# A change to a kernel

A Trainium2 kernel in Tile. Each change is traced through the code before it is run; then its result is given, and at the end why.

## The inputs

From the reference program:

~~~python
D_MODEL = 1024
BATCH = 1
SEQ = 256
DEPTH = 2
N_EVEN = (DEPTH + 1) // 2
N_ODD = DEPTH // 2
DN_ALPHA = (2.0 * DEPTH) ** 0.25
DN_BETA = (8.0 * DEPTH) ** -0.25
LN_EPS = 1e-5
NEG = -1e30
Q_BLOCK = 128
GM_WIDTH = D_MODEL // 2
GM_GROUPS = 4
GM_GROUP_DIM = GM_WIDTH // GM_GROUPS
GM_CHUNK = 128
MLA_HEADS = 8
MLA_NOPE = 64
MLA_ROPE = 32
MLA_V = 64
MLA_Q_RANK = D_MODEL // 4
MLA_KV_RANK = D_MODEL // 8
ROPE_BASE = 10000.0
AB_IN = 2 * GM_WIDTH + MLA_Q_RANK + MLA_KV_RANK + MLA_ROPE
AB_MIX = GM_WIDTH + MLA_HEADS * MLA_V
AB_SPLITS = (GM_WIDTH, 2 * GM_WIDTH, 2 * GM_WIDTH + MLA_Q_RANK,
             2 * GM_WIDTH + MLA_Q_RANK + MLA_KV_RANK)
NSA_HEADS = 16
NSA_GROUPS = 2
NSA_HPG = NSA_HEADS // NSA_GROUPS
NSA_DH = 64
NSA_CMP_LEN = 32
NSA_CMP_STRIDE = 16
NSA_CMP_HIDDEN = 256
NSA_SEL_LEN = 64
NSA_TOPK = 8
NSA_SEL_QBLOCK = 64
NSA_WINDOW = 512
NSA_BRANCHES = 3
NSA_KV = NSA_GROUPS * NSA_DH
C_MIX = NSA_HEADS * NSA_DH
NSA_FORCE = 1e4
MOE_GROUPS = 4
~~~

The reference program's inputs, by name, type and shape:

~~~text
x: float32 [1, 256, 1024]
positions: int32 [1, 256]
ab_w_in: float32 [1, 1024, 1440]
ab_gm_ln_g: float32 [1, 512]
ab_gm_ln_b: float32 [1, 512]
ab_gm_ws: float32 [1, 4, 128, 128]
ab_gm_bs: float32 [1, 4, 128]
ab_mla_q_norm: float32 [1, 256]
ab_mla_kv_norm: float32 [1, 128]
ab_mla_w_uq: float32 [1, 256, 768]
ab_mla_w_uk: float32 [1, 128, 512]
ab_mla_w_uv: float32 [1, 128, 512]
ab_w_o: float32 [1, 1024, 1024]
c_w_in: float32 [1, 1024, 1840]
c_cmp_pos: float32 [1, 2, 32, 64]
c_w_ck1: float32 [1, 2048, 256]
c_w_ck2: float32 [1, 256, 64]
c_w_cv1: float32 [1, 2048, 256]
c_w_cv2: float32 [1, 256, 64]
c_gate_b: float32 [1, 48]
c_w_o: float32 [1, 1024, 1024]
moe_w_rg: float32 [2, 1024, 4]
moe_b_rg: float32 [2, 4]
moe_w_re: float32 [2, 1024, 32]
moe_b_re: float32 [2, 32]
moe_w_gate: float32 [2, 32, 1024, 256]
moe_w_up: float32 [2, 32, 1024, 256]
moe_w_down: float32 [2, 32, 256, 1024]
ln1_g: float32 [2, 1024]
ln1_b: float32 [2, 1024]
ln2_g: float32 [2, 1024]
ln2_b: float32 [2, 1024]
~~~

## The kernel

This version passes the check below. Parts that the changes do not touch are left out, as marked.

~~~python
import math
from contextlib import ExitStack
from functools import partial
import numpy as np
import concourse.bass as bass
import concourse.tile as tile
from concourse import mybir
from concourse.masks import make_identity
F32 = mybir.dt.float32
F32R = mybir.dt.float32r
BF16 = mybir.dt.bfloat16
I32 = mybir.dt.int32
AF = mybir.ActivationFunctionType
ALU = mybir.AluOpType
AX = mybir.AxisListType.X
PSUM = bass.MemoryType.PSUM
SEQ, D = 256, 1024
ALPHA = float(4.0 ** 0.25)
EPS = 1e-5
NEG = -1e30
KC = D // 128
HEADS0, NOPE, ROPE = 8, 64, 32
SCALE0 = float((NOPE + ROPE) ** -0.5)
SCALE1 = 0.125
NBLK = 15
GELU_A = math.sqrt(0.044715)
GELU_B = math.sqrt(2.0 / math.pi)
NQ = 8
NR = 40
RING = 21
BUFS = (4, 4)
SM = (14, 5)
# ... lines 33 to 38 stand in the diff
         + [(f"WO{i}", 2048) for i in range(4)],
         [("KVC", 2048), ("NAT0", 1216), ("NAT1", 1472), ("KSW", 2048), ("CK0", 2048), ("CK1", 2048), ("CV0", 2048),
          ("CV1", 2048)] + [(f"Q{i}", 2048) for i in range(4)] + [(f"WO{i}", 2048) for i in range(4)])
ORDER = ("A0 P xTl P P A1 P V0 V1 U0 P U1 P xTh yTh P X P qT UQ UKV Z kT Y SG WO1 P yTl P P M M M WO3 P WO2 M  "
         "M M WO0 M M M P M M M P M P M P M M",
         "NAT1 P P NAT0 P KSW xTl xTh P P KVC P Q0 P P X Z P QA Y Q1 P P P CK0 CK1 CV1 CV0 Q2 P P QB Q3 M P M  "
         "M WO0 P M P M M WO2 M M P WO1 M WO3 M M P M M P M M M M M")
WARM = (4, 0)
W1 = (7, 0)
AUTO = (6, 7)
PV = (1,)
WP = ()
POOL = ((1, 3), (9, 10))
PLAN = dict(p=[-4.8, 1.9, 5.2, 7.3, 10.0, 15.9, 18.9, 24.2, 28.5, 36.3, 40.5, 46.0], spl=2.6, pq=0.65,
            nat=8.5, blk=[6.0, 15.5], cmp=[15.1, 17.1], key=10.2,
            net=[20.0, 20.4, 22.1, 22.5, 24.6, 25.1, 26.5], qe=2.4,
            cm=[[29.1, 30.3, 31.3, 32.3], [54.8, 55.7, 55.8, 58.4]],
            b=[22.2, 28.0, 35.7, 43.1, 50.6, 57.9, 63.5, 73.7], s=[-1.7, 0.0, 1.5], hi=1.1, ex=1.1, we=2.3,
# ... lines 57 to 71 stand in the diff
        for n in range(NBLK):
# ... lines 73 to 78 stand in the diff
    c[:, C_FRQ] = np.tile(freq, 8)
    for r in (0, 64):
        c[r:r + 32, C_FRQ + 1] = 0.25
        c[r:r + 32, C_FRQ + 2] = math.pi / 2
        c[r:r + 64, C_FRQ + 3] = 1.0
        c[r + 32:r + 48, C_FRQ + 3] = -1.0
    mask = np.where(p[:, None] >= p[None, :], 0.0, NEG)
    return c, np.concatenate([p[:, None] < p[None, :], mask], 1).astype(np.float32)
class Ring:
    def __init__(self, pool, nc, size):
        self.pool, self.nc = pool, nc
        self.items, self.tiles, self.at = [], {}, 0
        self.places = list(range(size))
    def add(self, key, src=None, cols=2048, dtype=F32):
        self.items.append((key, src, cols, dtype))
    def pump(self, upto=None):
        while self.at < len(self.items) and self.places and (upto is None or self.at < upto):
            key, src, cols, dtype = self.items[self.at]
            place = self.places.pop(0)
            t = self.pool.tile([128, 2048], dtype, name=f"ring{self.at}", tag=f"ring{place}", bufs=1)
# ... lines 99 to 104 left out
    def renew(self, key, dtype):
        place = self.tiles[key][1]
        self.renewed = getattr(self, "renewed", 0) + 1
        t = self.pool.tile([128, 2048], dtype, name=f"renewed{self.renewed}", tag=f"ring{place}", bufs=1)
        self.tiles[key] = (t, place)
    def free(self, *keys):
        self.places += [self.tiles[key][1] for key in keys]
        self.pump()
def trunk(ctx, tc, a, out):
    nc = tc.nc
    consts = ctx.enter_context(tc.tile_pool(name="consts", bufs=1))
    ringp = ctx.enter_context(tc.tile_pool(name="ring", bufs=1))
    work = ctx.enter_context(tc.tile_pool(name="work", bufs=1))
    psum = ctx.enter_context(tc.tile_pool(name="psum", bufs=1, space=PSUM))
    V, S, G, T = nc.vector, nc.scalar, nc.gpsimd, nc.tensor
    cnt = [0]
    def nm(p):
        cnt[0] += 1
        return f"{p}_{cnt[0]}"
    def w4(dt=F32):
        return work.tile([128, 1024], dt, name=nm("w4"), tag="w4", bufs=2)
    def p2(dt=F32):
        return work.tile([128, 512], dt, name=nm("p2"), tag="p2", bufs=BUFS[0])
# ... lines 128 to 131 left out
    def sm(n):
        size = 18 if n <= 18 else 64
        return work.tile([128, size], F32, name=nm("sm"), tag=f"s{size}", bufs={18: SM[0], 64: SM[1]}[size])[:, :n]
    def k1(dt=F32):
        return work.tile([128, 256], dt, name=nm("k1"), tag="k1", bufs=BUFS[1])
    def ps(tag):
        bufs = {"A": 2, "S": 2, "T": 2, "O": 1, "C": 1}[tag]
        return psum.tile([128, 512], F32, name=nm("ps" + tag), tag=tag, bufs=bufs)
    def mm(o, lhsT, rhs, start, stop):
        T.matmul(o, lhsT, rhs, start=start, stop=stop, skip_group_check=True)
    x = consts.tile([128, 2, D], F32, name="x")
    cst = consts.tile([128, C_END], F32, name="cst")
    tri = k1()
    posi = k1(I32)[:, 0:128]
# ... lines 146 to 150 left out
    ring = Ring(ringp, nc, RING)
    m0, m1, moe = a["m0"], a["m1"], a["moe"]
    pairs = [0, 0]
    def add(layer, names):
        slots = {n: (i, c) for i, (n, c) in enumerate(SLOTS[layer])}
        pre = 0
        for e in names.split():
# ... lines 158 to 165 left out
            elif e in slots:
                i, c = slots[e]
# ... lines 168 to 170 left out
        add_moe(layer, pre, 12 * len(QUADS[layer]))
        ring.add(("R", layer))
    def add_moe(l, lo, hi):
        for i in range(lo, hi):
            q = QUADS[l][i // 12]
            ring.add((l, q, i % 12), moe[l, q, i % 12])
    for l in range(2):
        add(l, ORDER[l])
    def load_router(l):
        wr[0] = work.tile([128, KC, NR], F32, name=f"wr{l}", tag="wr", bufs=1)
        nc.sync.dma_start(wr[0], a["wr"][l].rearrange("p (k n) -> p k n", k=KC))
    def first_loads():
# ... lines 183 to 189 left out
        dma(cst, a["cst"])
# ... lines 191 to 197 left out
    ident = consts.tile([128, 128], F32, name="ident")
# ... lines 199 to 207 left out
    def first_constants():
        make_identity(nc, ident)
        V.tensor_copy(idb, ident)
    def more_constants():
# ... lines 212 to 216 left out
        V.tensor_scalar(aident, ident, ALPHA, None, op0=ALU.mult)
        V.tensor_copy(maskb, tri[:, 128:256])
        V.tensor_copy(trib, tri[:, 0:128])
    def bcast_rows(o, row, n):
        for i in range(n):
            mm(o[:, i * 128:(i + 1) * 128], ident[:, row + i:row + i + 1].to_broadcast([128, 128]), vec, i == 0, True)
    def rsqrt(v, eps, scale=None):
        n = v.shape[-1]
        t, r = sm(n), sm(n)
        if scale is None:
            V.tensor_scalar(t, v, eps, None, op0=ALU.add)
        else:
            V.tensor_scalar(t, v, scale, eps, op0=ALU.mult, op1=ALU.add)
        G.tensor_tensor(r, t, mhalf[:, :n], op=ALU.pow)
        return r
    HALF = [slice(0, 512), slice(512, 1024)]
    turns = [0]
    def split(src, n, small=False, sub=None):
        if small:
            w = []
            turns[0] += 1
            for h in range(n // 512):
                w.append([quarter(small - 1, turns[0] % 2 * 2 + i) for i in range(2)] if h else (p2(F32R), p2(F32R)))
                evac_split(*w[h], src[:, HALF[h]])
# ... lines 241 to 244 left out
        S.activation(hi, src, AF.Copy)
        (sub or V).tensor_tensor(lo, src, hi.bitcast(F32), op=ALU.subtract)
        return key, (hi, lo)
    def evac_split(hi, lo, src):
        S.activation(hi, src, AF.Copy)
        V.tensor_tensor(lo, src, hi.bitcast(F32), op=ALU.subtract)
# ... lines 251 to 254 left out
    def transpose_x(h, l, t, f):
        p = ps("T")
        for i in range(4):
            k = 4 * f + i
            T.transpose(p[:, i * 128:(i + 1) * 128], x[:, t, k * 128:(k + 1) * 128], ident)
        sl = (slice(None), slice(4 * f, 4 * f + 4), slice(t * 128, (t + 1) * 128))
        p = p.rearrange("p (k n) -> p k n", k=4)
        S.activation(h[sl], p, AF.Copy)
        return lambda: V.tensor_tensor(l[sl], p, h[sl].bitcast(F32), op=ALU.subtract)
    def warm(n, tag="T"):
        if n == 0:
            return
        p = ps(tag)
# ... lines 268 to 272 left out
    class Fill:
# ... lines 274 to 283 left out
        def rest(self):
# ... lines 285 to 287 left out
    class Splits:
# ... lines 289 to 294 left out
        def ahead(self):
            if self.at < len(self.parts):
                key, c0, n, last = self.parts[self.at]
                self.ready.append(split(ring.get(key)[:, c0:c0 + n], n, self.layer + 1 if self.at in self.small else 0, G if self.at in self.pool else V))
                if last:
                    ring.free(key)
# ... lines 301 to 306 left out
        def done(self):
            key = self.out.pop(0)
            if key is not None:
                ring.free(key)
    def gelu2(o, src, n, shape=None):
        b, c = p2()[:, :n], p2()[:, :n]
        S.activation(b, src, AF.Square, scale=GELU_A)
        V.scalar_tensor_tensor(c, b, 1.0, src, op0=ALU.add, op1=ALU.mult)
        S.activation(b, c, AF.Tanh, scale=GELU_B)
# ... lines 316 to 319 left out
    def stats(src, st=None):
        if st is None:
            st = sm(12).rearrange("p (h s) -> p h s", h=2)
            for h in range(2):
                V.bn_stats(st[:, h], src[h])
        mv = sm(2)
        V.bn_aggr(mv, st)
        return mv[:, 0:1], rsqrt(mv[:, 1:2], EPS)
    def gain_bias(l):
        o = ring.get(("R", l))
        for i in range(4):
            p = ps("T")
            bcast_rows(p, 32 * l + 16 + 4 * i, 4)
            S.activation(o[:, 512 * i:512 * i + 512], p, AF.Copy)
        return o[:, 0:1024], o[:, 1024:2048]
    def router_prep(l):
        w = wr[0]
        g, b = [col[:, P_LN + 16 * l + 8 * j:P_LN + 16 * l + 8 * j + 8, None].to_broadcast([128, KC, NR]) for j in range(2)]
        t = p2()
        wb, sums = t[:, 0:KC * NR].rearrange("p (k n) -> p k n", k=KC), t[:, KC * NR:(KC + 2) * NR]
        G.tensor_tensor(wb, w, b, op=ALU.mult)
        G.tensor_tensor(w, w, g, op=ALU.mult)
        for i, v in enumerate((wb, w)):
            V.tensor_reduce(sums[:, i * NR:(i + 1) * NR], v.rearrange("p k n -> p n k"), axis=AX, op=ALU.add)
        p = ps("C")
        mm(p[:, 0:2 * NR], oneh.to_broadcast([128, 128]), sums, True, False)
        mm(p[:, 0:NR], ident[:, V_RB + l:V_RB + l + 1].to_broadcast([128, 128]), vec[:, 0:NR], False, True)
        r = work.tile([128, 2, NR], F32, name=nm("rb"), tag="rb", bufs=2)
# ... lines 348 to 354 left out
    def project(l):
        acc = [[ps("A"), ps("A")], [ps("S"), ps("S")]]
        ks = WO_ORDER[l]
        ws = Splits([((f"WO{k // 2}", l), k % 2 * 1024, 1024, k ^ 1 in ks[:j]) for j, k in enumerate(ks)], 1, SMALL, layer=l)
        ys = [y_parts(l, k) for k in range(KC)]
        held = []
        def products(t, i):
            k = ks[i]
            if i == 0:
                for h in range(2):
                    mm(acc[t][h], aident, x[:, t, HALF[h]], True, False)
            y = [part[:, t * 128:(t + 1) * 128] for part in ys[k]]
            for h in range(2):
                w = held[i][h] if i in SMALL else [part[:, HALF[h]] for part in held[i]]
                mm3(acc[t][h], y, w, False, i == KC - 1)
# ... lines 370 to 376 left out
        return acc, step, products
    def close_mixer(l, rb, acc, step, products):
        nn, nm_ = [], []
        def raw(t):
            for h in range(2):
                S.activation(x[:, t, HALF[h]], acc[t][h], AF.Copy)
            return x[:, t], *stats(acc[t])
        def affine(h, of):
            p = ps("T")
            bcast_rows(p, 32 * l + 8 * of + 4 * h, 4)
            for t in range(2):
                xs = x[:, t, HALF[h]]
                V.tensor_tensor(xs, xs, p, op=(ALU.mult, ALU.add)[of])
        affines = [partial(affine, h, of) for h in range(2) for of in range(2)]
        def normalise(t):
            n, mean, r = nn[t]
            nmr = sm(1)
            V.scalar_tensor_tensor(nmr, mean, -1.0, r, op0=ALU.mult, op1=ALU.mult)
            nm_.append(nmr)
            for h in range(2):
                S.activation(n[:, HALF[h]], n[:, HALF[h]], AF.Identity, bias=nmr, scale=r)
        def scaled(t, o):
            r, nmr = nn[t][2], nm_[t]
            lb, lg = sm(NR), sm(NR)
# ... lines 401 to 403 left out
        for j in range(AUTO[l], KC):
# ... lines 405 to 408 left out
        products(1, KC - LAG)
        o0 = logits(l, xt)
        for i in range(KC - LAG + 1, KC):
            products(1, i)
        ring.free(*[(k, l) for k in (("yTh", "yTl"), ("QA", "QB"))[l]], ("X", l))
        w32 = work.tile([128, 2, 32], F32, name=nm("w32"), tag="w32", bufs=1)
        lg0 = scaled(0, o0)
        nn.append(raw(1))
        acc2 = [[ps("A"), ps("A")], [ps("S"), ps("S")]]
        for h in range(2):
            mm(acc2[0][h], zerob, idb[:, None, :].to_broadcast([128, 4, 128]), True, False)
        warm(2)
        xt = transposed(nn[1][0], True)
        selb = work.tile([128, 2, 32], BF16, name=nm("selb"), tag="selb", bufs=1)
        weights0 = route(lg0, 0, selb, w32)
        normalise(1)
        o1 = logits(l, xt)
        for h in range(2):
# ... lines 427 to 433 stand in the diff
        warm(W1[1])
        c = P_LN + 16 * l
        xg = halves_of(w4())
        gain = col[:, c:c + 8], col[:, c + 8:c + 16]
        second = pick(dd, xg, gain)
        def rest():
# ... lines 440 to 446 stand in the diff
        for i, (t, h) in enumerate(steps):
            for t1, h1 in steps[begun:i + ahead]:
                V.scalar_tensor_tensor(x[:, t1, HALF[h1]], acc[t1][h1], mr[t1][0], g[:, HALF[h1]], op0=ALU.subtract, op1=ALU.mult)
            begun = max(begun, i + ahead)
            if i == 0:
                mean, r = mr[1]
                rest, nmr = x[:, 1, HALF[1]], sm(1)
                V.scalar_tensor_tensor(nmr, mean, -1.0, r, op0=ALU.mult, op1=ALU.mult)
                S.activation(rest, acc[1][1], AF.Identity, bias=nmr, scale=r)
                G.tensor_tensor(rest, rest, g[:, HALF[1]], op=ALU.mult)
                G.tensor_tensor(rest, rest, b[:, HALF[1]], op=ALU.add)
            V.scalar_tensor_tensor(x[:, t, HALF[h]], x[:, t, HALF[h]], mr[t][1], b[:, HALF[h]], op0=ALU.mult, op1=ALU.add)
            after(t, h)
        after(1, 1)
    def rotary():
        cs = k1()
        ang, rr, rk_, pf, pr = [t[:, i:i + 128] for t in (p2(), p2()) for i in (0, 128, 256)][:5]
        G.tensor_copy(pf, posi)
        G.tensor_scalar(ang, pf, cst[:, C_FRQ:C_FRQ + 1], None, op0=ALU.mult)
        G.tensor_scalar(rr, ang, 1.0 / (2 * math.pi), cst[:, C_FRQ + 1:C_FRQ + 2], op0=ALU.mult, op1=ALU.add)
        G.tensor_scalar(rk_, rr, 12582912.0, None, op0=ALU.add)
        G.tensor_scalar(rr, rk_, 12582912.0, None, op0=ALU.subtract)
        c1 = 6.28125
        c2 = float((np.array([2 * math.pi - c1], np.float32).view(np.uint32) & np.uint32(0xFFFFF000)).view(np.float32)[0])
        c3 = float(np.float32(2 * math.pi - c1 - c2))
# ... lines 472 to 474 left out
        G.tensor_scalar(rk_, ang, cst[:, C_FRQ + 2:C_FRQ + 3], 3.1415925, op0=ALU.add, op1=ALU.min)
        G.tensor_scalar(rr, rk_, -3.1415925, None, op0=ALU.max)
        G.memset(cs[:64], 1.0)
        def sine():
            for h in range(2):
                r = slice(64 * h, 64 * h + 64)
                S.activation(cs[64:128, 128 * h:128 * h + 128], rr[r], AF.Sin, scale=cst[r, C_FRQ + 3:C_FRQ + 4])
        return cs, sine
    def natural_rotary(cs):
        pt = ps("T")
        for t in range(2):
            T.transpose(pt[:, t * 128:(t + 1) * 128], cs[:, t * 128:(t + 1) * 128], ident)
        csn = k1()
        S.activation(csn, pt[:, :256], AF.Copy)
        return csn
    def mixer0():
        def halves(keys, width, depth=1):
            return Splits([(key, f * 2 * width, 2 * width, f == 1) for key in keys for f in range(2)], depth)
        def natural(ws, width, o):
            for i in range(4):
                w = ws.next()
                for t in range(2):
                    for kk in range(2):
                        k = 2 * i + kk
                        mm3(o[t][:, :width], (xh[:, k, t * 128:(t + 1) * 128], xl[:, k, t * 128:(t + 1) * 128]),
                            (w[0][:, kk * width:(kk + 1) * width], w[1][:, kk * width:(kk + 1) * width]), k == 0, k == KC - 1)
                    yield
                ws.done()
        pa = [ps("S"), ps("S")]
        with tc.manual_schedule():
            first_loads()
            xh = ring.get(("xTh", 0)).rearrange("p (k n) -> p k n", k=KC)
            xl = ring.get(("xTl", 0)).rearrange("p (k n) -> p k n", k=KC)
# ... lines 508 to 523 left out
        sc = w4()
        cqT = sc[:, 0:512].rearrange("p (k n) -> p k n", k=2)
        ckvT = sc[:, 512:768]
        g2 = w4().rearrange("p (t n) -> p t n", t=2)
# ... lines 528 to 536 left out
        for g in range(4):
            G.affine_select(ws[:, g], ws[:, g], pattern=[[1, 128]], compare_op=ALU.is_ge, fill=0.0, base=0,
                            channel_multiplier=-1)
        def gated():
            pv = [ps("A"), ps("A")]
# ... lines 542 to 547 left out
            pu = [ps("A"), ps("A")]
            for i in range(4):
                w = wu.next()
                for kk in range(2):
                    k = 2 * i + kk
                    for g in range(4):
# ... lines 554 to 558 left out
                        mm(o, wlo, xh[:, k], False, k == KC - 1)
                wu.done()
                if i < 2:
                    t = i
                    st, mv = sm(6), sm(2)
# ... lines 564 to 566 left out
                    V.scalar_tensor_tensor(g2[:, t], g2[:, t], mv[:, 0:1], sg[:, 0:512], op0=ALU.subtract, op1=ALU.mult)
                    V.scalar_tensor_tensor(g2[:, t], g2[:, t], r, sg[:, 512:1024], op0=ALU.mult, op1=ALU.add)
                yield
            ring.free(("xTh", 0), ("xTl", 0), "SG")
            for b in range(2):
                gelu2(ug[:, 2 * b:2 * b + 2].rearrange("p g n -> p (g n)"), pu[b], 512)
            for t in range(2):
                p = ps("C")
# ... lines 575 to 577 left out
                y = p2().rearrange("p (g n) -> p g n", g=4)
                n = slice(t * 128, (t + 1) * 128)
                V.scalar_tensor_tensor(y, p.rearrange("p (g n) -> p g n", g=4), 0.5, ug[:, :, n], op0=ALU.mult, op1=ALU.mult)
                evac_split(yh[:, 0:4, n], yl[:, 0:4, n], y)
# ... lines 582 to 584 left out
        for t in range(2):
            ss = sm(2)
            c = ug_[:, HALF[t]]
            S.activation(c[:, 0:256], pa[t][:, 0:256], AF.Square, scale=1.0 / 16.0, accum_out=ss[:, 0:1])
            S.activation(c[:, 256:384], pa[t][:, 256:384], AF.Square, scale=float(128 ** -0.5), accum_out=ss[:, 1:2])
# ... lines 590 to 593 left out
        for t in range(2):
            c, r = cl[t]
            G.memset(c[:, 384:448], 0.0)
            tmp = sm(64)
            ct, sn = csn[:, t * 128 + 64:t * 128 + 96], csn[:, t * 128 + 96:t * 128 + 128]
            V.tensor_tensor(tmp[:, 0:32], pa[t][:, 384:416], ct, op=ALU.mult)
# ... lines 600 to 607 left out
        for t in range(2):
            p = ps("T")
            for i in range(4):
                T.transpose(p[:, i * 128:(i + 1) * 128], cl[t][0][:, i * 128:(i + 1) * 128], ident)
            pt.append(p)
        rb = router_prep(0)
        for t in range(2):
            n = slice(t * 128, (t + 1) * 128)
            p = pt[t]
            for k in range(2):
                S.activation(cqT[:, k, n], p[:, k * 128:(k + 1) * 128], AF.Copy, scale=col[:, P_QN + k:P_QN + k + 1])
# ... lines 619 to 621 left out
        def qk_heads(hp):
            p = ps("S")
# ... lines 624 to 628 left out
            p = ps("C")
            mm(p[:, 0:256], ukv[:, hp * 128:(hp + 1) * 128], ckvT, True, True)
            for j in range(2):
                S.activation(kT[:64, 2 * hp + j], p[64 * j:64 * j + 64, 0:256], AF.Copy)
        def scores(hp):
            sx = [ps("S"), ps("S")]
# ... lines 635 to 641 left out
            pr, mx, nb, su, r = [quarter(0, hp % 2 * 2 + t) for t in range(2)], sm(4), sm(4), sm(4), sm(4)
            for t in range(2):
                w, e = 128 * (t + 1), slice(2 * t, 2 * t + 2)
                V.tensor_reduce(mx[:, e], sx[t][:, 0:2 * w].rearrange("p (h n) -> p h n", h=2), axis=AX, op=ALU.max)
                V.tensor_scalar(nb[:, e], mx[:, e], -SCALE0, None, op0=ALU.mult)
                for j in range(2):
                    S.activation(pr[t][:, j * w:(j + 1) * w], sx[t][:, j * w:(j + 1) * w], AF.Exp,
                                 bias=nb[:, 2 * t + j:2 * t + j + 1], scale=SCALE0, accum_out=su[:, 2 * t + j:2 * t + j + 1])
# ... lines 650 to 657 left out
            for j in range(2):
                p = ps("T")
                T.transpose(p[:, 0:128], pr[0][:, j * 128:(j + 1) * 128], ident)
                T.transpose(p[:, 128:256], pr[1][:, j * 256:j * 256 + 128], ident)
                T.transpose(p[:, 256:384], pr[1][:, j * 256 + 128:j * 256 + 256], ident)
                t = quarter(0, 6 + j)
                (S.activation(t[:, :384], p[:, :384], AF.Copy) if j == 0 else V.tensor_copy(t[:, :384], p[:, :384]))
                tt.append(t)
            yield
            o = ps("O")
# ... lines 668 to 675 left out
            p = ps("S")
# ... lines 677 to 700 left out
    def open_mixer1(acc, g, b, mr):
# ... lines 702 to 711 left out
        pn = [ps("C"), ps("O")]
# ... lines 713 to 722 left out
        late = []
# ... lines 724 to 746 left out
    def mixer1(xh, xl, pn):
# ... lines 748 to 754 left out
        out, part = {}, {}
# ... lines 756 to 842 left out
        kcs = work.tile([128, 64], F32R, name="kcs", tag="kcs", bufs=1).rearrange("p (a g n) -> p a g n", a=2, g=2)
        cmask = cst[:, C_CMP:C_CMP + 32].rearrange("p (t n) -> p t n", t=2)
        nk = work.tile([128, 2, 16], F32, name="nk", tag="nk", bufs=1)
        def cleared():
            zz = sm(64)
# ... lines 848 to 850 left out
        def second():
            pk2 = tmp["pk2"] = ps("C")
# ... lines 853 to 857 left out
        def compressed_kv():
            pk2, kf, vcc = tmp["pk2"], sm(30), sm(64)
            V.tensor_scalar(kf[0:64], pk2[0:64, 0:30], 0.5, None, op0=ALU.mult)
            S.activation(vcc[0:120], pk2[0:120, 64:128], AF.Copy)
            kfv = kf[0:64].rearrange("p (g n) -> p g n", g=2)
            for r in range(2):
                rows = slice(r * 64, r * 64 + 64)
                V.tensor_copy(kcs[rows, 0, :, 0:15], kfv)
                V.tensor_tensor(kcs[rows, 1, :, 0:15], kfv, kcs[0:64, 0, :, 0:15].bitcast(F32), op=ALU.subtract)
            V.tensor_tensor(vb, vcc[0:120, None, :].to_broadcast([120, 8, 64]),
                            cst[0:120, C_BLK:C_BLK + 8, None].to_broadcast([120, 8, 64]), op=ALU.mult)
            ring.free(("NAT1", 1))
        cm, cts = {}, {}
        def cmp_scores(hb):
            pcm = ps("C").rearrange("p (t b n) -> p t b n", t=2, b=8, n=32)
# ... lines 873 to 877 left out
        def cmp_exp(hb):
            pcm = cm[hb]
            e = cm[hb] = p2()[:, 0:240].rearrange("p (t b n) -> p t b n", t=2, b=8)
            ef = e.rearrange("p t b n -> p (t b) n")
            mx = sm(16)
# ... lines 883 to 885 left out
            V.tensor_reduce(mx, ef, axis=AX, op=ALU.max)
            V.tensor_tensor(ef, ef, mx[:, :, None].to_broadcast([128, 16, 15]), op=ALU.subtract)
            S.activation(ef, ef, AF.Exp)
        def cmp_weigh(hb):
            e = cm[hb]
            ef = e.rearrange("p t b n -> p (t b) n")
            su, fac = sm(16), sm(16)
            V.tensor_reduce(su, ef, axis=AX, op=ALU.add)
# ... lines 894 to 901 left out
        def cmp_turn(hb):
            p = ps("C")
            for t in range(2):
                T.transpose(p[0:120, t * 128:(t + 1) * 128], cm[hb][:, t].rearrange("p b n -> p (b n)"), ident)
            ct = cts[hb] = k1()
            S.activation(ct[0:120], p[0:120, 0:256], AF.Copy)
        UNITS = ((0, 0, (0, 1)), (4, 1, (0,)), (6, 1, (1,)))
        sx, pr, fc, pt, oc = {}, {}, {}, {}, {}
        def scores(c, u):
            hb, ci = divmod(c, 4)
            _, t, gs = UNITS[u]
            if u == 0:
                fc[c] = sm(8), sm(8), sm(8), sm(8)
            sx[c, u] = ps("S")
            w, n = 128 * (t + 1), 2 * len(gs)
            sv = sx[c, u].rearrange("p (g b n) -> p g b n", g=len(gs), b=2)
            for i, g in enumerate(gs):
# ... lines 919 to 922 left out
        def highest(c, u):
            i0, t, gs = UNITS[u]
            n = 2 * len(gs)
            V.tensor_reduce(fc[c][0][:, i0:i0 + n], sx[c, u].rearrange("p (a n) -> p a n", a=n), axis=AX, op=ALU.max, negate=True)
        def exps(c, u):
            i0, t, gs = UNITS[u]
# ... lines 929 to 932 left out
            for i in range(2 * len(gs)):
                S.activation(p[:, i * w:(i + 1) * w], sx[c, u][:, i * w:(i + 1) * w], AF.Exp, bias=nb[:, i0 + i:i0 + i + 1],
                             accum_out=su[:, i0 + i:i0 + i + 1])
        def weigh(c, u):
            i0, t, gs = UNITS[u]
            n, w = 2 * len(gs), 128 * (t + 1)
# ... lines 939 to 942 left out
            V.tensor_tensor(fac[:, e].rearrange("p (g b) -> p g b", b=2), rs[:, e].rearrange("p (g b) -> p g b", b=2),
                            gv[:, t, 1:3, gs[0]:gs[-1] + 1, c].rearrange("p b g -> p g b"), op=ALU.mult)
# ... lines 945 to 950 left out
        def turn(c, j):
            g, b = divmod(j, 2)
            p = pt[c, j] = ps("T")
            T.transpose(p[:, 0:128], pr[c, 0][:, (2 * g + b) * 128:(2 * g + b + 1) * 128], ident)
            T.transpose(p[:, 128:256], pr[c, 1 + g][:, b * 256:b * 256 + 128], ident)
            T.transpose(p[:, 256:384], pr[c, 1 + g][:, b * 256 + 128:b * 256 + 256], ident)
        def turned(c, j):
            p = pt[c, j]
            t = pt[c, j] = quarter(1, 6 + j) if j < 2 else spare[:, 512 * j - 1024:512 * j - 512]
            (V.tensor_copy if j in PV else lambda o, i: S.activation(o, i, AF.Copy))(t[:, :384], p[:, :384])
        def apply(c, j):
            g, b = divmod(j, 2)
            if j == 0:
                oc[c] = ps("O")
# ... lines 965 to 972 left out
        def mixed(c):
            evac_split(*y_parts(1, c), oc[c][:, 0:256])
# ... lines 975 to 988 left out
        for f, t in zip((hidden, gathered, gelu_1, gelu_2, gelu_3, second, compressed_kv), Z["net"]):
# ... lines 990 to 993 left out
        for c in range(8):
            at(Z["p"][4 + c] + Z["qe"], queries, c)
            b = Z["b"][c]
            for u in range(3):
# ... lines 998 to 1000 left out
                at(t + Z["ex"], exps, c, u)
# ... lines 1002 to 1012 left out
        ring.free(("Y", 1), ("Z", 1))
        ring.renew(("X", 1), F32R)
    iota0, iota1 = cst[:, C_IOTA:C_IOTA + 32], cst[:, C_IOTA + 1:C_IOTA + 33]
    def bc(v, *shape):
        return v.to_broadcast([128, *shape])
    def transposed(n, act=False):
        xt = w4().rearrange("p (k n) -> p k n", k=KC)
        for f in range(2):
            p = ps("T")
            for i in range(4):
                k = 4 * f + i
                T.transpose(p[:, i * 128:(i + 1) * 128], n[:, k * 128:(k + 1) * 128], ident)
            dst = xt[:, 4 * f:4 * f + 4].rearrange("p k n -> p (k n)")
            (S.activation(dst, p, AF.Copy) if act or f == 0 else V.tensor_copy(dst, p))
        return xt
    def logits(l, xt):
        o = ps("C")[:, 0:NR]
        for k in range(KC):
            mm(o, xt[:, k], wr[0][:, k], k == 0, k == KC - 1)
        return o
    def route(o, t, selb, w32):
        buf = work.tile([128, 192], F32, name=nm("rt"), tag="rt", bufs=2)
        at = [0]
# ... lines 1036 to 1038 left out
        ix = work.tile([128, 16], mybir.dt.uint32, name=nm("ix"), tag="ix", bufs=2)
# ... lines 1040 to 1043 left out
        V.tensor_tensor(ne, iota0[:, 0:4], bc(ix[:, 0:1], 4), op=ALU.not_equal)
        V.scalar_tensor_tensor(em.rearrange("p (g e) -> p g e", g=4), bc(ne[:, :, None], 4, 8), NEG,
# ... lines 1046 to 1049 left out
        V.tensor_tensor(oh, bc(iota0[:, None, :], 2, 32), bc(ix[:, 8:10, None], 2, 32), op=ALU.is_equal)
        V.tensor_tensor(selb[:, t], oh[:, 0], oh[:, 1], op=ALU.add)
        def weights():
            at[0] = 117
            ng, ge, gs, d, p12, w = b(1), b(4), b(1), b(1), b(2), b(32)
            V.tensor_scalar(ng, gm[:, 0:1], -1.0, None, op0=ALU.mult)
            S.activation(ge, o[:, 0:4], AF.Exp, bias=ng, accum_out=gs)
            V.tensor_tensor(d, em8[:, 1:2], em8[:, 0:1], op=ALU.subtract)
            S.activation(d, d, AF.Exp)
            den = b(1)
            V.scalar_tensor_tensor(den, d, 1.0, gs, op0=ALU.add, op1=ALU.mult)
            V.reciprocal(den, den)
            V.tensor_scalar(p12[:, 0:1], den, 0.5, None, op0=ALU.mult)
            V.scalar_tensor_tensor(p12[:, 1:2], den, 0.5, d, op0=ALU.mult, op1=ALU.mult)
# ... lines 1064 to 1072 stand in the diff
        mm(p[:, 0:32], trib, selb[:, 0], False, False)
        mm(p[:, 32:64], trib, selb[:, 1], False, True)
# ... lines 1075 to 1105 stand in the diff
    def places(q, rt, base, new=None):
        dd = (new or p2)()
        rk = rt[0][:, :, 4 * q:4 * q + 4, None]
        if isinstance(base, float):
            at = C_IOTA + 1 - int(base)
            V.tensor_tensor(dd[:, 0:256].rearrange("p (t e s) -> p t e s", t=2, e=4), rk.to_broadcast([128, 2, 4, 32]),
                            cst[:, None, None, at:at + 32].to_broadcast([128, 2, 4, 32]), op=ALU.is_equal)
            return dd
        for t in range(2):
            V.scalar_tensor_tensor(dd[:, t * 128:(t + 1) * 128].rearrange("p (e s) -> p e s", e=4),
                                   rk[:, t].to_broadcast([128, 4, 32]), base,
                                   iota1[:, None, :].to_broadcast([128, 4, 32]), op0=ALU.add, op1=ALU.is_equal)
        return dd
    def pick(d, xg, gain=None):
        def half(f):
            p = [ps("T")] * 2 if gain is None else [ps("T"), ps("T")]
            for i in range(4):
                k = 4 * f + i
                for t in range(2):
                    mm(p[i // 2][:, i * 128:(i + 1) * 128], x[:, t, k * 128:(k + 1) * 128], d[:, t * 128:(t + 1) * 128], t == 0, t == 1)
            dst = xg[f]
            if gain is None:
                (S.activation(dst, p[0], AF.Copy) if f == 0 else V.tensor_copy(dst, p[0]))
                return
            for i in range(4):
                k = 4 * f + i
                n = slice(i * 128, (i + 1) * 128)
                if i // 2:
                    V.tensor_scalar(dst[:, n], p[1][:, n], gain[0][:, k:k + 1], gain[1][:, k:k + 1], op0=ALU.mult, op1=ALU.add)
                else:
# ... lines 1136 to 1142 stand in the diff
        p = ps(tr)
        for t in range(2):
# ... lines 1145 to 1163 stand in the diff
                late[0].pop(0)()
                if k == KC - 1:
                    late[0].pop(0)()
            slot = ring.get((l, q, k))
            for (xg, _, _), p in zip(gs, hp):
# ... lines 1169 to 1176 stand in the diff
            gs = [late[1]()]
        hs = []
        for (_, _, wsl), p in zip(gs, hp):
            e = p2()
            e, h = e[:, 0:256], e[:, 256:512]
            S.activation(e, p[:, 0:256], AF.Tanh, scale=0.5)
            V.scalar_tensor_tensor(e, e, 1.0, p[:, 0:256], op0=ALU.add, op1=ALU.mult)
            V.scalar_tensor_tensor(h, e, wsl, p[:, 256:512], op0=ALU.mult, op1=ALU.mult)
            hs.append((e, h))
        res = nxt() if nxt is not None else None
        hts = []
        for ht, h in hs:
            p = ps(tr)
            for f in range(2):
                T.transpose(p[:, f * 128:(f + 1) * 128], h[:, f * 128:(f + 1) * 128], ident)
            S.activation(ht, p[:, 0:256], AF.Copy)
            hts.append(ht)
        halves_ = [(0, 512, (8, 9)), (512, 1024, (10, 11))]
        if q == QUADS[l][-1]:
            halves_[1:] = [(512, 768, (10,)), (768, 1024, (11,))]
        st = [sm(18).rearrange("p (h s) -> p h s", h=3) for _ in range(2)] if last else None
        mr = []
        for i, (c0, c1, slots) in enumerate(halves_):
            yp, n = [ps("T")[:, :c1 - c0] for _ in gs], c1 - c0
            for f in range(2):
                slot = ring.get((l, q, slots[f % len(slots)]))
                for p, ht in zip(yp, hts):
# ... lines 1204 to 1210 stand in the diff
                    y = p2(F32R)
                    y = y[:, 0:256], y[:, 256:512]
                    evac_split(*y, p[:, c - c0:c - c0 + 256])
                    for part in y:
                        for t in range(2):
                            mm(acc[t][c // 512][:, c % 512:c % 512 + 256], dt[:, t * 128:(t + 1) * 128], part, False, False)
            if last:
                for t in range(2):
                    V.bn_stats(st[t][:, i], acc[t][c0 // 512][:, c0 % 512:c0 % 512 + n])
        if last:
            return [stats(None, s) for s in st]
# ... lines 1222 to 1231 stand in the diff
                    for h in range(2):
                        mm(acc[t][h], aident, x[:, t, HALF[h]], False, False)
            if i == 1 and l == 0:
# ... lines 1235 to 1241 stand in the diff
    for l in range(2):
        p = project(l)
        for j in range(AUTO[l]):
            p[1](j)
        with tc.manual_schedule():
            m = close_mixer(l, *m, *p)
        acc, gb, gs, rb1 = moe_layer(l, *m)
# ... lines 1249 to 1255 stand in the diff
                ln2(acc, *gb, mr, lambda t, h: nc.sync.dma_start(o[:, t, HALF[h]], x[:, t, HALF[h]]), 2)
                return
            m = open_mixer1(acc, *gb, mr)
        mixer1(*m)
        m = (rb1,)
def pack(i):
    z = lambda *s: np.zeros(s, np.float32)
    f = lambda k: np.asarray(i[k])
    def rows(w):
        return w.reshape(-1, 128, w.shape[-1]).transpose(1, 0, 2)
    m0 = z(12, 128, 2048)
    w = f("ab_w_in")[0]
    u, v, a = rows(w[:, 0:512]), rows(w[:, 512:1024]), rows(w[:, 1024:1440])
# ... lines 1269 to 1273 left out
    m0[4] = np.concatenate([uq, uq[..., 80:96], uq[..., 64:80]], -1).reshape(128, -1)
# ... lines 1275 to 1282 left out
    m1[0] = np.stack([kc, vc], 1).reshape(128, -1)
    nat = np.concatenate([vs, vw, rows(w[:, 1792:1840])], -1)
# ... lines 1285 to 1287 left out
    m1[3] = np.stack([ks, kw], 1).reshape(128, -1)
# ... lines 1289 to 1294 left out
    moe = np.empty((2, NQ, 12, 128, 2048), np.float32)
    gu = moe[:, :, 0:8].reshape(2, NQ, 8, 128, 4, 2, 256)
    for j, k in enumerate(("moe_w_gate", "moe_w_up")):
        gu[..., j, :] = f(k).reshape(2, NQ, 4, 8, 128, 256).transpose(0, 1, 3, 4, 2, 5)
    moe[:, :, 0:8] = gu.reshape(2, NQ, 8, 128, 2048)
    dn = f("moe_w_down").reshape(2, NQ, 4, 2, 128, 2, 512).transpose(0, 1, 5, 3, 4, 2, 6)
    moe[:, :, 8:12] = dn.reshape(2, NQ, 4, 128, 2048)
    for l in range(2):
        q = QUADS[l][-1]
        dn = f("moe_w_down")[l, 4 * q:4 * q + 4, :, 512:].reshape(4, 2, 128, 2, 256)
        moe[l, q, 10:12] = dn.transpose(3, 2, 0, 1, 4).reshape(2, 128, 2048)
# ... lines 1306 to 1317 left out
    col[:, P_QN:P_QN + 2] = f("ab_mla_q_norm")[0].reshape(2, 128).T
    col[:, P_KVN] = f("ab_mla_kv_norm")[0]
    col[:, P_POS:P_POS + 32] = f("c_cmp_pos")[0].reshape(2, 16, 2, 64).transpose(2, 3, 0, 1).reshape(128, 32)
    for l in range(2):
        for j, k in enumerate(("ln1_g", "ln1_b")):
            c = P_LN + 16 * l + 8 * j
            col[:, c:c + 8] = f(k)[l].reshape(8, 128).T
    cst, tri = constants()
# ... lines 1326 to 1328 left out
    return {"x": f("x"), "pos": f("positions"), "m0": m0, "m1": m1, "moe": moe, "vec": vec, "col": col,
            "wr": np.ascontiguousarray(wr).reshape(2, 128, KC * NR), "cst": cst, "tri": tri}
def kernel(**inputs):
    import concourse.bacc as _bacc
    from concourse.bass_utils import run_bass_kernel_spmd as _run
    arrays = {f"in_{k}": np.ascontiguousarray(v) for k, v in pack(inputs).items()}
# ... lines 1335 to 1337 left out
    out = nc.dram_tensor("out", (1, SEQ, D), F32, kind="ExternalOutput").ap()
# ... lines 1339 to 1342 left out
~~~

## The check

Each version is built for the chip and then run in the instruction-level simulator with its race detector on. The run must end, and the outputs must be finite and agree with the reference within bounds. A version can fail by a data race, a semaphore race, a deadlock, NaN or inf, wrong values, a read of memory that it has not written, or a refusal by the build. The simulator fills memory that was never written with NaN and refuses most reads of bytes that still belong to an earlier tile. Tile gives a tile its slot at its first write; tiles of one tag take their slots in the order in which the code first writes them, while other ready work may be reordered; a deadlock over slots is found when the kernel is built. The race detector takes semaphore waits and drains, with what follows from them, as order. Queue order serves between TensorE's matmuls and transposes, except in the row-tile case below; on another engine it does not order a compute instruction's write after an earlier compute instruction's read, whatever the distance. It also counts as data races, when nothing orders them, two engines on one PSUM bank and 32-partition quadrant, reads included; two matmuls from different row tiles of one tiling mode into one bank and quadrant; and two Pool instructions in which different Q7 cores both read or both write the same 16 partitions, the cores being counted from each operand's start partition. A wait on an engine's compute instruction covers its earlier compute instructions. Most reads of SBUF or PSUM bytes last written under another tensor's name are refused, padding included.

## Change 1, to the kernel above

~~~diff
--- before.py
+++ after.py
@@ -33,6 +33,7 @@
 STATIC_CHUNKS = ([1, 1, 1, 1, 1, 1, 1, 1], [1, 1, 1, 1, 1, 1, 2, 2])
 QUADS = ([0, 1, 2, 3, 4, 5, 6, 7], [0, 4, 6, 7, 1, 2, 5, 3])
 LAG = 2
+OVERFLOW_AT = 6
 W3 = (7, 6)
 SMALL = (0, 2, 4, 6)
 SLOTS = ([("A0", 1664), ("A1", 1664), ("V0", 2048), ("V1", 2048), ("UQ", 2048), ("UKV", 1536), ("U0", 2048), ("U1", 2048)]
@@ -57,15 +58,15 @@
             t=[5.0, 5.3, 6.6, 8.4], cp=0.4, av=1.0, ca=10.1, ev=10.8,
             dt=[0, 2.9, 0, 5.7, 0.0, -0.7, 0.1, 0.9])
 WO_ORDER = ([4, 5, 6, 0, 1, 2, 3, 7], [0, 1, 2, 3, 4, 5, 6, 7])
-C_IOTA, C_THR, C_SEL, C_CMP, C_BLK, C_FRQ, C_END = np.cumsum(
-    [0, 65, 7, 30, 32, 8, 4]).tolist()
+C_IOTA, C_THR, C_SEL, C_CMP, C_BLK, C_FRQ, C_CAP, C_END = np.cumsum(
+    [0, 65, 7, 30, 32, 8, 4, 16]).tolist()
 V_GMG, V_GMB, V_GMS, V_RB, V_GATE = 64, 68, 72, 76, 78
 P_QN, P_KVN, P_POS, P_LN, P_END = 0, 2, 3, 35, 67
 def constants():
     c = np.zeros((128, C_END), np.float32)
     p = np.arange(128)
     c[:, C_IOTA:C_IOTA + 65] = np.arange(65)
-    c[:, C_THR:C_THR + 7] = 32.0 * np.arange(1, 8)
+    c[:, C_THR:C_THR + 7] = 32.0 * np.arange(7)
     for m in range(30):
         c[:, C_SEL + m] = (p % 32) == m
     for t in range(2):
@@ -73,6 +74,8 @@
             c[:, C_CMP + t * 16 + n] = (t * 128 + p) >= 16 * n + 31
     for b in range(8):
         c[:, C_BLK + b] = 0.5 * ((p // NBLK) == b)
+    for l in range(2):
+        c[:, C_CAP + 8 * l:C_CAP + 8 * l + 8] = 32.0 * np.array(STATIC_CHUNKS[l])
     half = ROPE // 2
     freq = np.exp(np.float32(-math.log(10000.0)) * np.arange(half, dtype=np.float32)
                   / np.float32(half)).astype(np.float32)
@@ -427,7 +430,7 @@
             mm(acc2[1][h], zerob, idb[:, None, :].to_broadcast([128, 4, 128]), True, False)
         warm(W1[0])
         weights1 = route(scaled(1, o1), 1, selb, w32)
-        rk, ct, counts = rank(selb)
+        rk, ct, counts = rank(l, selb)
         rt = rk, w32, ct
         dd = places(0, rt, 0.0, k1)
         counts()
@@ -440,7 +443,7 @@
             weights0()
             weights1()
             return (xg, *back(0, rt, dd, "O"))
-        return rt, acc2, (xg, [second] + affines, rest, (weights0, weights1), gain)
+        return rt, acc2, (xg, [second] + affines, rest)
     def ln2(acc, g, b, mr, after, ahead=1):
         steps = [(0, 0), (0, 1), (1, 0)]
         begun = 0
@@ -1064,9 +1067,9 @@
             V.tensor_scalar(w, oh[:, 0], p12[:, 0:1], None, op0=ALU.mult)
             V.scalar_tensor_tensor(w32[:, t], oh[:, 1], p12[:, 1:2], w, op0=ALU.mult, op1=ALU.add)
         return weights
-    def rank(selb):
+    def rank(l, selb):
         rk = work.tile([128, 2, 32], F32, name=nm("rk"), tag="rk", bufs=1)
-        ct = work.tile([128, 8], I32, name=nm("ct"), tag="ct", bufs=1)
+        ct = work.tile([128, 1], I32, name=nm("ct"), tag="ct", bufs=1)
         p = ps("T")
         mm(p[:, 32:64], oneb, selb[:, 0], True, False)
         mm(p[:, 64:96], oneb, selb[:, 0], False, False)
@@ -1075,31 +1078,66 @@
         mm(p[:, 64:96], oneb, selb[:, 1], False, True)
         V.scalar_tensor_tensor(rk, p[:, 0:64].rearrange("p (t e) -> p t e", t=2), 1.0, selb, op0=ALU.add, op1=ALU.mult)
         def counts():
-            with nc.allow_low_precision("counts"):
-                V.tensor_reduce(ct, p[:, 64:96].rearrange("p (q e) -> p q e", q=8), axis=AX, op=ALU.max)
+            most, over = sm(17), sm(7)
+            V.tensor_reduce(most[:, 0:8], p[:, 64:96].rearrange("p (q e) -> p q e", q=8), axis=AX, op=ALU.max)
+            V.tensor_tensor(most[:, 8:16], most[:, 0:8], cst[:, C_CAP + 8 * l:C_CAP + 8 * l + 8], op=ALU.subtract)
+            V.tensor_reduce(most[:, 16:17], most[:, 8:16], axis=AX, op=ALU.max)
+            V.tensor_tensor(over, bc(most[:, 16:17], 7), cst[:, C_THR:C_THR + 7], op=ALU.is_gt)
+            with nc.allow_low_precision("chunks"):
+                V.tensor_reduce(ct, over, axis=AX, op=ALU.add)
         return rk, ct, counts
-    def overflow(l, q, rt, acc, before=(), gain=None):
-        n0 = STATIC_CHUNKS[l][q]
-        ct = rt[2]
-        count = nc.values_load(ct[0:1, q:q + 1], min_val=0, max_val=SEQ,
-                               skip_runtime_bounds_check_because="the tokens of one expert")
-        with tc.If(count > 32 * n0):
-            for f in before:
-                f()
-            base = work.tile([128, 1], F32, name=nm("base"), tag="base", bufs=1)
-            V.memset(base, -32.0 * n0)
-            cf, ex = sm(1), sm(7)
-            nx = work.tile([128, 1], I32, name=nm("nx"), tag="nx", bufs=1)
-            V.tensor_copy(cf, ct[:, q:q + 1])
-            V.tensor_tensor(ex, bc(cf, 7), cst[:, C_THR:C_THR + 7], op=ALU.is_gt)
-            with nc.allow_low_precision("chunks"):
-                V.tensor_reduce(nx, ex, axis=AX, op=ALU.add)
-            n = nc.values_load(nx[0:1, 0:1], min_val=0, max_val=7,
-                               skip_runtime_bounds_check_because="a sum of seven zeros and ones")
-            with tc.For_i(n0, n + 1):
-                g = gather(q, rt, base, "O", gain)
-                experts(l, q, [g], acc, False, False, "O")
+    def overflow(l, rt, acc):
+        n = nc.values_load(rt[2][0:1, 0:1], min_val=0, max_val=7,
+                           skip_runtime_bounds_check_because="a sum of seven zeros and ones")
+        with tc.If(n > 0):
+            base = work.tile([128, 2], F32, name=nm("base"), tag="base", bufs=1)
+            for i in range(2):
+                V.memset(base[:, i:i + 1], -32.0 * (i + 1))
+            with tc.For_i(0, n), tc.manual_schedule():
+                for q in range(NQ):
+                    i = STATIC_CHUNKS[l][q] - 1
+                    more(l, q, gather(q, rt, base[:, i:i + 1], "O"), acc)
                 V.tensor_scalar(base, base, -32.0, None, op0=ALU.add)
+    def more(l, q, g, acc):
+        xg, dt, wsl = g
+        def piece(k, j):
+            w = p2()
+            nc.sync.dma_start(w, moe[l, q, k][:, j * 512:(j + 1) * 512])
+            return w
+        p = ps("C")
+        for k in range(KC):
+            for j in range(4):
+                mm(p[32 * j:32 * j + 32], xg[k // 4][:, k % 4 * 128 + 32 * j:k % 4 * 128 + 32 * j + 32], piece(k, j),
+                   k == 0, k == KC - 1)
+        e = p2()
+        e, h = e[:, 0:256], e[:, 256:512]
+        S.activation(e, p[:, 0:256], AF.Tanh, scale=0.5)
+        V.scalar_tensor_tensor(e, e, 1.0, p[:, 0:256], op0=ALU.add, op1=ALU.mult)
+        V.scalar_tensor_tensor(h, e, wsl, p[:, 256:512], op0=ALU.mult, op1=ALU.mult)
+        p = ps("T")
+        for f in range(2):
+            T.transpose(p[:, f * 128:(f + 1) * 128], h[:, f * 128:(f + 1) * 128], ident)
+        ht = p2()[:, 0:256]
+        S.activation(ht, p[:, 0:256], AF.Copy)
+        for c0 in (0, 512):
+            yp = ps("T")
+            for f in range(2):
+                for j in range(4):
+                    hf = ht[:, f * 128 + 32 * j:f * 128 + 32 * j + 32]
+                    o = yp[32 * j:32 * j + 32]
+                    if c0 and q == QUADS[l][-1]:
+                        for i in range(2):
+                            mm(o[:, i * 256:(i + 1) * 256], hf, piece(10 + i, j)[:, f * 256:(f + 1) * 256],
+                               f == 0 and i == 0, f == 1)
+                    else:
+                        mm(o, hf, piece((8, 10)[c0 // 512] + f, j), f == 0, f == 1)
+            for c in range(c0, c0 + 512, 256):
+                y = p2(F32R)
+                y = y[:, 0:256], y[:, 256:512]
+                evac_split(*y, yp[:, c - c0:c - c0 + 256])
+                for part in y:
+                    for t in range(2):
+                        mm(acc[t][c // 512][:, c % 512:c % 512 + 256], dt[:, t * 128:(t + 1) * 128], part, False, False)
     def gathers(l, rt, q):
         n = STATIC_CHUNKS[l][q]
         return [gather(q, rt, -32.0 * c, "O" if n == 1 else "T") for c in range(n)]
@@ -1136,7 +1174,7 @@
                     S.activation(dst[:, n], p[0][:, n], AF.Identity, scale=gain[0][:, k:k + 1], bias=gain[1][:, k:k + 1])
         half(0)
         return lambda: half(1)
-    def back(q, rt, dd, tr):
+    def back(q, rt, dd, tr, often=True):
         d, dw = dd[:, 0:256], (p2() if dd.shape[1] == 256 else dd[:, 256:512])[:, 0:256]
         V.tensor_tensor(dw.rearrange("p (t e s) -> p t e s", t=2, e=4), d.rearrange("p (t e s) -> p t e s", t=2, e=4),
                         rt[1][:, :, 4 * q:4 * q + 4, None].to_broadcast([128, 2, 4, 32]), op=ALU.mult)
@@ -1145,19 +1183,20 @@
             T.transpose(p[:, t * 128:(t + 1) * 128], d[:, t * 128:(t + 1) * 128], ident)
         for t in range(2):
             mm(p[:, 256:257], dw[:, t * 128:(t + 1) * 128], oneh, t == 0, t == 1)
-        dt = k1(F32R)
+        dt = k1(F32R) if often else p2(F32R)[:, 0:256]
         S.activation(dt, p[:, 0:256], AF.Copy)
-        wsl = work.tile([128, 1], F32, name=nm("wsl"), tag="wsl", bufs=4)
+        wsl = work.tile([128, 1], F32, name=nm("wsl"), tag="wsl" if often else "wslo", bufs=4 if often else 1)
         V.tensor_copy(wsl, p[:, 256:257])
         return dt, wsl
     def halves_of(t):
         return t[:, HALF[0]], t[:, HALF[1]]
-    def gather(q, rt, base, tr, gain=None):
+    def gather(q, rt, base, tr):
         dd = places(q, rt, base)
-        xg = halves_of(w4()) if isinstance(base, float) else (p2(), p2())
-        pick(dd, xg, gain)()
-        return xg, *back(q, rt, dd, tr)
-    def experts(l, q, gs, acc, last, stream, tr, nxt=None, late=None):
+        often = isinstance(base, float)
+        xg = halves_of(w4()) if often else (p2(), p2())
+        pick(dd, xg)()
+        return xg, *back(q, rt, dd, tr, often)
+    def experts(l, q, gs, acc, last, tr, nxt=None, late=None):
         hp = [ps("CO"[i]) for i in range(len(gs))]
         for k in range(KC):
             if late and k >= KC // 2:
@@ -1169,8 +1208,7 @@
                 for j in range(4):
                     mm(p[32 * j:32 * j + 32], xg[k // 4][:, k % 4 * 128 + 32 * j:k % 4 * 128 + 32 * j + 32],
                        slot[:, j * 512:(j + 1) * 512], k == 0, k == KC - 1)
-            if stream:
-                ring.free((l, q, k))
+            ring.free((l, q, k))
             if last:
                 warm(WARM[0], "O")
         if late:
@@ -1204,7 +1242,7 @@
                     for j in range(4):
                         c = j * 512 + (f * n if n < 512 else 0)
                         mm(p[32 * j:32 * j + 32], ht[:, f * 128 + 32 * j:f * 128 + 32 * j + 32], slot[:, c:c + n], f == 0, f == 1)
-                if stream and (f or len(slots) == 2):
+                if f or len(slots) == 2:
                     ring.free((l, q, slots[f % len(slots)]))
             for p, (_, dt, _) in zip(yp, gs):
                 for c in range(c0, c1, 256):
@@ -1222,10 +1260,11 @@
         return res
     def moe_layer(l, rt, acc, begun):
         rb = None
-        gs, late = [(begun[0], None, None)], begun[1:3]
+        gs, late = [(begun[0], None, None)], begun[1:]
         for i, q in enumerate(QUADS[l][:-1]):
-            overflow(l, q, rt, acc, *(() if i else begun[3:]))
-            gs = experts(l, q, gs, acc, False, True, "O" if STATIC_CHUNKS[l][q] == 1 else "T",
+            if i == OVERFLOW_AT:
+                overflow(l, rt, acc)
+            gs = experts(l, q, gs, acc, False, "O" if STATIC_CHUNKS[l][q] == 1 else "T",
                          lambda: gathers(l, rt, QUADS[l][i + 1]), None if i else late)
             if i == 0:
                 for t in range(2):
@@ -1235,7 +1274,6 @@
                 load_router(1)
             if i == 2 and l == 0:
                 rb = router_prep(1)
-        overflow(l, QUADS[l][-1], rt, acc)
         return acc, gain_bias(l), gs, rb
     o = out.rearrange("b (t p) d -> p (b t) d", p=128)
     m = mixer0()
@@ -1249,7 +1287,7 @@
         tc.no_sync_barrier()
         with tc.manual_schedule():
             q = QUADS[l][-1]
-            mr = experts(l, q, gs, acc, True, True, "O" if STATIC_CHUNKS[l][q] == 1 else "T")
+            mr = experts(l, q, gs, acc, True, "O" if STATIC_CHUNKS[l][q] == 1 else "T")
         tc.no_sync_barrier()
         with tc.manual_schedule():
             if l == 1:
~~~

### Trace

1. Hunks in order.
- `OVERFLOW_AT = 6` is new.
- `cst` gains `C_CAP` (16 columns). `C_THR` becomes 0, 32, ..., 192. `C_CAP` holds 32 times `STATIC_CHUNKS[l]`.
- `rank` takes `l`. `close_mixer` no longer returns the weight closures and `gain`.
- `ct` becomes [128, 1] I32. `counts` takes `sm(17)` (tag s18) and `sm(7)` (s18).
- `overflow` runs once per layer: `tc.If`, `tc.For_i(0, n)`, `base` [128, 2].
- New `more`: weights by DMA into `p2` tiles (tag p2, 4 slots), PSUM tags C and T, adds into `acc`.
- `back` takes `often`. When it is false, `dt` is a p2 tile and `wsl` has tag wslo.
- `gather` loses `gain`. `experts` loses `stream` and always frees ring places.
- `moe_layer` calls `overflow` at `i == 6` only. The trailing call goes.

2. Constants. The cumsum of [0, 65, 7, 30, 32, 8, 4, 16] gives 0, 65, 72, 102, 134, 142, 146, 162: eight values for eight names. `C_CAP + 8*l + 8` reaches 162 for l = 1, which equals `C_END`. `dma(cst, a["cst"])` fills the whole tile.

3. `counts`. `p[:, 64:96]` holds the totals per expert. `most[:, 0:8]` is the maximum per quad, `most[:, 8:16]` the excess over capacity, `most[:, 16]` the largest excess. An excess of 1 passes threshold 0 only, so n = 1. An excess of 33 gives n = 2. An excess of 224 gives n = 7, the `max_val`. Each column of `most` is written before it is read. Each VectorE instruction has at most one PSUM input, and the I32 reduce sits inside `allow_low_precision`. All of this is legal and correct.

4. `base`. Column 0 starts at -32 and column 1 at -64. A one-chunk quad takes ranks 33 to 64 on trip 0, and a two-chunk quad takes 65 to 96. Both columns drop by 32 per trip. A quad with no excess gets an all-zero selection and adds zero. The arithmetic agrees with `places`.

5. Is `x` in its final form at `i == 6`? The `affines` run in `late` during quad 0, so `pick(dd, xg)` without `gain` is right. `weights0` and `weights1` run in `rest`, also at quad 0, so `w32` is written. `acc` has been started by the `zerob` matmuls, so adds with `False, False` accumulate.

6. PSUM and small tags at the `If`. Outside the block, `gs` for quad index 6 is live. In layer 1 `QUADS[1][6]` is 5, with `STATIC_CHUNKS[1][5] = 1`, so `gs` holds one w4, one k1 and one wsl tile and no p2 tile. The C tile of `hp` is taken only inside `experts`, after the block. The four column tiles `p[32*j:32*j+32]` lie in different quadrants of one bank and contract over 128 rows. The Trainium skill, "PSUM — Partial Sum Buffer", allows column tiles to share a bank. The two groups of the last quad carry `start` only at `f == 0 and i == 0`, and the `i == 1` write lands on cleared bits in disjoint columns and overwrites. PSUM gives no fault.

7. Tag p2 in the overflow `gather`, 4 slots, first writes in code order. Assume all four are free at entry.
- `places`: `dd = p2()`, written in columns 0:256. Live count 1.
- `xg = (p2(), p2())`: `pick` writes `xg[0]` in `half(0)` and `xg[1]` in `half(1)`. Live count 3.
- `back`: `dd.shape[1]` is 512, so `dw` is `dd[:, 256:512]` and no new tile is taken.
- `dt = p2(F32R)[:, 0:256]`, written by `S.activation(dt, p[:, 0:256], AF.Copy)`. This is the fourth slot. It needs the transposes of `d` and the `dw` matmuls, which need no new p2 tile.
- `dd` is last read by the transposes and the `dw` matmuls in `back`, then released.
On entry to `more`, `xg[0]`, `xg[1]` and `dt` are live and one slot is free.

8. First loop of `more`. Does a piece always find a slot? `piece(0, 0)` takes the free slot. Its only reader is its matmul, which needs `xg[0]` and the C bank. `piece(0, 1)` takes the same slot after that matmul, and so on through k = 3. After k = 3, `xg[0]` is released and two slots rotate. After k = 7, j = 3, `xg[1]` is released. Only `dt` stays. The loop is slow but never blocks.

9. Middle of `more`. `e = p2()` makes 2 live (`dt`, `e`). `h` is read by two transposes into a T tile. `ht = p2()` makes 3 for a moment, and `e` is released once the transposes end, since `h` and `e` have no later reader. Live: `dt`, `ht`.

10. Down projection, c0 = 0. Pieces (8, 0..3) and (9, 0..3) rotate through two free slots, each read by one matmul. `y = p2(F32R)` is written by `evac_split` after them and read by four matmuls into `acc`. The second `y` takes the fourth slot. At c0 = 512 the pieces wait for a `y` to go, and the `y` matmuls precede them in TensorE program order and need only `dt` and `y`. No cycle forms. For the last quad, `piece(10 + i, j)[:, f*256:(f+1)*256]` matches the packing `dn.transpose(3, 2, 0, 1, 4)`: slot i is the column block, columns are expert, f, 256. For other quads, slot `8 + f` or `10 + f` matches the order half, f in `pack`.

11. Next quad in the same trip. `dd` needs a slot, freed when `ht` or a `y` goes, all by earlier work. `xg[0]`, `xg[1]` and the new `dt` wait on the old `dt` and `y`, whose readers are earlier TensorE instructions. `wslo` has one slot; its reader is the `h` instruction of the previous quad, which comes earlier on VectorE. T has two slots: `pick` without gain uses one per half, `yp` one per c0. Quad 7 ends the same way.

12. Is the entry assumption of step 7 true? The last `experts` call leaves `e`/`ht` and `y` tiles whose readers all precede the block, and the `dd` of the static gather is finished in `back`. `router_prep(1)` was at `i == 2`, and its result sits in tag rb. Dtypes: `xg`, pieces and `ht` are F32 pairs, and `dt` with `y` are both F32R. The piece DMA is F32 to F32 on the SP queue, with no cast.

13. Removed code. The old per-quad blocks read ring tiles without freeing them, so the ring order is unchanged. `begun[1:]` is now the same two entries as `begun[1:3]`. With the per-quad `If` blocks gone, the scheduler may interleave quads, and Tile draws the dependencies. How `tc.manual_schedule()` nests in `For_i` is not printed, and the Trainium skill does not say. SBUF grows by 64 bytes of `cst` and a wslo slot while the nx tag goes.

14. Weighing. No printed line gives a certain fault. The riskiest new access is the p2 rotation in `more`, where three of four slots are held at entry. It is closed by `dd` dying in `back`, so that one slot stays free for `piece`. A slot deadlock at build is the next most likely outcome, then a refusal over the loop form. The forecast is a pass.

Verdict before the run: it passes the check (chance of passing: 62 in 100).

### Result

The version passed the check.

## Why change 1 passed

A near version deadlocked:

~~~text
DeadlockException: Deadlock detected!
Tile w4_266_2114 (needed by I-2093, BassTileConditionalBlock from kernel.py::1092) is waiting for a slot of tag 'w4' of pool 'work' (bufs=2); only 1 of that tag's slots is held (by w4_251_1997), but this control-flow block can't start until as many are free as its body uses.
Tile ring131_3886 (needed by I-3887, InstDMACopy from kernel.py::103) is waiting for a slot of tag 'ring1' of pool 'ring' (bufs=1); all of that tag's slots are held by ring110_1821.
Tile ring132_3892 (needed by I-3893, InstDMACopy from kernel.py::103) is waiting for a slot of tag 'ring20' of pool 'ring' (bufs=1); all of that tag's slots are held by ring111_1827.
[cut]
~~~

From that version to this one:

~~~diff
--- before.py
+++ after.py
@@ -1110,5 +1110,5 @@
                 mm(p[32 * j:32 * j + 32], xg[k // 4][:, k % 4 * 128 + 32 * j:k % 4 * 128 + 32 * j + 32], piece(k, j),
                    k == 0, k == KC - 1)
-        e, ht = p2(), k1()
+        e = p2()
         e, h = e[:, 0:256], e[:, 256:512]
         S.activation(e, p[:, 0:256], AF.Tanh, scale=0.5)
@@ -1118,4 +1118,5 @@
         for f in range(2):
             T.transpose(p[:, f * 128:(f + 1) * 128], h[:, f * 128:(f + 1) * 128], ident)
+        ht = p2()[:, 0:256]
         S.activation(ht, p[:, 0:256], AF.Copy)
         for c0 in (0, 512):
@@ -1174,5 +1175,5 @@
         half(0)
         return lambda: half(1)
-    def back(q, rt, dd, tr):
+    def back(q, rt, dd, tr, often=True):
         d, dw = dd[:, 0:256], (p2() if dd.shape[1] == 256 else dd[:, 256:512])[:, 0:256]
         V.tensor_tensor(dw.rearrange("p (t e s) -> p t e s", t=2, e=4), d.rearrange("p (t e s) -> p t e s", t=2, e=4),
@@ -1183,7 +1184,7 @@
         for t in range(2):
             mm(p[:, 256:257], dw[:, t * 128:(t + 1) * 128], oneh, t == 0, t == 1)
-        dt = k1(F32R)
+        dt = k1(F32R) if often else p2(F32R)[:, 0:256]
         S.activation(dt, p[:, 0:256], AF.Copy)
-        wsl = work.tile([128, 1], F32, name=nm("wsl"), tag="wsl", bufs=4)
+        wsl = work.tile([128, 1], F32, name=nm("wsl"), tag="wsl" if often else "wslo", bufs=4 if often else 1)
         V.tensor_copy(wsl, p[:, 256:257])
         return dt, wsl
@@ -1192,7 +1193,8 @@
     def gather(q, rt, base, tr):
         dd = places(q, rt, base)
-        xg = halves_of(w4())
+        often = isinstance(base, float)
+        xg = halves_of(w4()) if often else (p2(), p2())
         pick(dd, xg)()
-        return xg, *back(q, rt, dd, tr)
+        return xg, *back(q, rt, dd, tr, often)
     def experts(l, q, gs, acc, last, tr, nxt=None, late=None):
         hp = [ps("CO"[i]) for i in range(len(gs))]
~~~

The deciding rule comes from the message, not from a skill page: a control-flow block "can't start until as many are free as its body uses". At `i == OVERFLOW_AT` the gather for the next quad is already made. Its `xg` (tag w4), `dt` (k1) and `wsl` are read by `experts`, whose `hp` tile of tag C follows the block's own C tiles in code order, so they cannot be released before the block.

In the near version `gather` took `xg = halves_of(w4())` inside the block too, once for each of eight quads. Tag w4 has two slots. One was held by `w4_251_1997`, likely that waiting `xg`, and the one free slot was not enough for I-2093. The ring waits likely follow from this, because the matmuls that read the held ring tiles sit in `experts`, behind the block.

The line that keeps this version right is `xg = halves_of(w4()) if often else (p2(), p2())`. With a tile as `base`, `often` is false and the body takes no w4. The static gathers still take w4, but outside any block. The `often` choices for `dt` and `wsl`, together with `ht = p2()[:, 0:256]` in place of a k1 tile, keep the body off k1 and wsl, of which the waiting gather holds one slot each. They likely prevent the same wait; that case alone is not run. No p2 tile is held across the `If`.

Whether the inputs give `n > 0` is not shown, so the values from `more` may be not run.

On a chip. No chip run of this version is shown, and a pass in the simulator leaves that open.

The trace in hindsight. Steps 6 and 12 decided it: the waiting `gs` holds w4, k1 and wsl and no p2 tile. The trace never stated the entry rule of the block, and step 14 ranked the p2 rotation inside `more` as the main risk. The fault of the near version lay at entry, over w4. Step 6 counted layer 1 only; in layer 0 the quad is 6, also one chunk. Step 13 left `tc.manual_schedule()` inside `For_i` open, and the build accepts it. The pass also settles the slot doubts of steps 7 to 11. Steps 4 and 10 are confirmed only if the block ran, which is not shown.

To carry over. When code is moved into a `tc.If` or `For_i` block, list the tags its body allocates and the tiles that stay live across the block. For each tag shared with a live tile that the body does not use, check that the slots left free at entry cover what the body uses, at most all of the tag's slots.
